# Two-layer trunk: mixed attention, dense FFN, then top-two mixture of experts

A Trainium2 kernel in Tile, and a series of changes to it. Each change is traced through the code, then its result is given.

Layer 0 runs the four attention groups of `mixer` and a dense FFN; layer 1 runs `mixer` again and then `moe`, which ends with the final norm. DMAs on `nc.sync` stream weights into `ring` (in `moe` also into `more`), from which `Split` makes, in `half`, a rounded `hi` on ScalarE and a remainder `lo` on VectorE, and `mm3` forms a product from three matmuls into a PSUM bank of tag `pj`, `sc` or `tp`. `moe` walks 56 steps of eight experts by seven chunks of 512 hidden columns: `up`, `gated`, `turn` and `down`, with `back` after each expert's last chunk. `gather` collects up to 128 tokens per expert, and the block under `tc.If` handles the tokens beyond that. Semaphores follow from tile reads and writes, slots of one tag are granted in the order of first writes, and `after` adds issue-order edges on one engine.

## The inputs

The reference program's inputs, by name, type and shape:

~~~text
x: float32 [1, 256, 1024]
c: float32 [1, 1024]
ada_w: float32 [2, 1024, 6144]
ada_b: float32 [2, 6144]
mix_norm_g: float32 [2, 1024]
ffn_norm_g: float32 [2, 1024]
w_in: float32 [2, 1024, 3016]
w_out: float32 [2, 1024, 1024]
diff_lambda: float32 [2, 4, 32]
diff_norm_g: float32 [2, 64]
mla_q_norm_g: float32 [2, 256]
mla_kv_norm_g: float32 [2, 128]
mla_w_uq: float32 [2, 256, 384]
mla_w_ukv: float32 [2, 128, 512]
band_rel_bias: float32 [2, 4, 257]
ffn_w1: float32 [1, 1024, 2816]
ffn_w3: float32 [1, 1024, 2816]
ffn_w2: float32 [1, 2816, 1024]
moe_router: float32 [1, 1024, 8]
moe_w1: float32 [1, 8, 1024, 3584]
moe_w3: float32 [1, 8, 1024, 3584]
moe_w2: float32 [1, 8, 3584, 1024]
final_norm_g: float32 [1024]
~~~

## The kernel

This version passes the check below. Parts that the changes do not touch are left out, as marked.

~~~python
import math
from contextlib import ExitStack, nullcontext
import numpy as np
import concourse.bass as bass
import concourse.tile as tile
from concourse import mybir
from concourse._compat import with_exitstack
F32 = mybir.dt.float32
F32R = mybir.dt.float32r
BF = mybir.dt.bfloat16
I32 = mybir.dt.int32
U32 = mybir.dt.uint32
AF = mybir.ActivationFunctionType
ALU = mybir.AluOpType
AX = mybir.AxisListType
PSUM = bass.MemoryType.PSUM
P = 128
T = 256
D = 1024
KC = 8
D_IN = 3016
D_FF = 2816
D_FFE = 3584
NE = 8
EPS = 1e-6
NEG = -1.0e30
LOWEST = -3.0e38
S_C, S_MG, S_FG, S_AB, S_QG, S_KG, S_DG, N_S = 0, 8, 24, 40, 136, 140, 142, 144
C_TRI, C_IOTA, C_ALIBI, C_MASK, C_ROPE, N_C = 0, 128, 256, 1280, 1536, 1792
@with_exitstack
def trunk(ctx, tc, I, out):
    nc = tc.nc
    pe, act, dve, pool = nc.tensor, nc.scalar, nc.vector, nc.gpsimd
    const = ctx.enter_context(tc.tile_pool(name="const", bufs=1))
    ring = ctx.enter_context(tc.tile_pool(name="ring", bufs=NRAW))
    half = ctx.enter_context(tc.tile_pool(name="half", bufs=NHALF))
    main = ctx.enter_context(tc.tile_pool(name="main", bufs=1))
    ps = ctx.enter_context(tc.tile_pool(name="ps", bufs=1, space=PSUM))
    def bank(tag):
        return ps.tile([P, 512], F32, name=tag, tag=tag, bufs={"pj": 4, "sc": 2, "tp": 2}[tag])
    act.preload_act_table_set("natural_log_exp_and_others")
    def load(src, a, b):
        raw = ring.tile([P, 2048], F32, name="raw")
        v = raw[:, :a * b].rearrange("p (a b) -> p a b", a=a)
        nc.sync.dma_start(v, src)
        return v
    def after(inst):
        return tc.issue_after(inst.ins) if inst is not None else nullcontext()
    class Split:
        def __init__(self, v, a, b, late=(None, None)):
            self.per = max(1, 1024 // b)
            self.parts = []
            for k in range(0, a, self.per):
                n = min(self.per, a - k)
                hi = half.tile([P, 1024], F32R, name="hi")[:, :n * b].rearrange("p (a b) -> p a b", a=n)
                lo = half.tile([P, 1024], F32R, name="lo")[:, :n * b].rearrange("p (a b) -> p a b", a=n)
                with after(late[1]):
                    act.copy(hi, v[:, k:k + n])
                with after(late[0]):
                    dve.tensor_sub(lo, v[:, k:k + n], hi.bitcast(F32))
                self.parts.append((hi, lo))
        def __call__(self, k, c0, c1):
            hi, lo = self.parts[k // self.per]
            return hi[:, k % self.per, c0:c1], lo[:, k % self.per, c0:c1]
    def load_split(src, a, b, late=(None, None)):
        return Split(load(src, a, b), a, b, late)
    def rows(w, r0, nk, c0, c1):
        return w[r0:r0 + nk * P, c0:c1].rearrange("(k p) n -> p k n", p=P)
    class Acc:
        def __init__(self, tag):
            self.t = bank(tag)
            self.first = True
        def mm(self, o, lhsT, rhs, stop=False):
            pe.matmul(o, lhsT, rhs, start=self.first, stop=stop, skip_group_check=True)
            self.first = False
        def mm3(self, o, s, m, stop=False):
            self.mm(o, s[0], m[0])
            self.mm(o, s[0], m[1])
            self.mm(o, s[1], m[0], stop)
    def put_split(hi, lo, src):
        act.copy(hi, src)
        dve.tensor_sub(lo, src, hi.bitcast(F32))
    sm = const.tile([P, N_S], F32)
    nc.sync.dma_start(sm, I["small"])
    ident = const.tile([P, P], F32)
    nc.sync.dma_start(ident, I["ident"])
    x_raw = load(I["x"].rearrange("b (t p) d -> p (b t) d", p=P), 2, D)
    cz = main.tile([P, KC, T], F32, name="oTl")[:, :, :64]
    dve.memset(cz, 0.0)
    cs = const.tile([P, KC], F32)
    sg = const.tile([P, KC], F32)
# ... lines 92 to 96 left out
    epst = const.tile([P, 1], F32)
    dve.memset(epst, EPS)
    mean = const.tile([P, 1], F32)
    dve.memset(mean, 1.0 / D)
    blocks = const.tile([P, P], F32)
# ... lines 102 to 104 left out
    ident_b = const.tile([P, P], BF)
    dve.tensor_copy(ident_b, ident)
    mods = {l: const.tile([P, 12, 4], F32, name=f"mods{l}") for l in range(2)}
    oz = const.tile([P, 64], F32)
    dve.memset(oz, 0.0)
    dve.memset(oz[:, 32:33], 1.0)
    class Ada:
        def __init__(self, l, chunks, tag):
            self.l, self.chunks, self.tag = l, chunks, tag
            self.todo = [(m, kh) for m in chunks for kh in range(2)]
            self.acc = None
        def load(self):
            m, kh = self.todo.pop(0)
            return m, kh, load(rows(I["ada_w"][self.l], kh * 512, 4, m * 512, m * 512 + 512), 4, 512)
        def add(self, m, z, w, stop):
            first = self.acc is None
            if first:
                self.acc = bank(self.tag)[:, :P]
            i = self.chunks.index(m)
            for j in range(4):
                pe.matmul(self.acc[32 * j:32 * j + 32], z[:, 32 - i:64 - i], w[:, j * P:j * P + P], start=first,
                          stop=stop, skip_group_check=True, tile_position=(0, 32 * j))
        def finish(self):
            l, c = self.l, self.chunks
            e = main.tile([P, 512], F32, name="rs")[:, :P]
            act.copy(e, self.acc)
            t = bank(self.tag)[:, :P]
            pe.transpose(t, e, ident)
            s = slice(c.start, c.stop, c.step)
            b = sm[:, S_AB + 48 * l:S_AB + 48 * l + 48].rearrange("p (m j) -> p m j", j=4)[:, s]
            dve.tensor_add(mods[l][:, s], t.rearrange("p (j i) -> p i j", j=4)[:, :len(c)], b)
        def step(self):
            m, kh, w = self.load()
            for r in range(4):
                self.add(m, cz[:, kh * 4 + r], w[:, r], not self.todo and r == 3)
            if not self.todo:
                self.finish()
    class Beside:
        def __init__(self, chunks):
            self.todo = [(l, m, kh) for l, m in chunks for kh in range(2)]
            self.sums = []
            self.tag = "pj"
        def step(self):
            l, m, kh = self.todo.pop(0)
            w = load(rows(I["ada_w"][l], kh * 512, 4, m * 512, m * 512 + 512), 4, 512)
            if kh == 0:
                if len(self.sums) == 2:
                    self.flush()
                self.sum = main.tile([P, 512], F32, name="ada", bufs=2)
# ... lines 154 to 160 left out
        def flush(self):
            l, m, v = self.sums.pop(0)
            b = bank(self.tag)
            for j in range(4):
                pe.matmul(b[32 * j:32 * j + 32, :P], oz[:, 32:64], v[:, j * P:j * P + P], start=True, stop=True,
                          skip_group_check=True, tile_position=(0, 32 * j))
            act.copy(v[:, :P], b[:, :P])
            pe.transpose(b[:, P:2 * P], v[:, :P], ident)
            a = S_AB + 48 * l + 4 * m
            dve.tensor_add(mods[l][:, m], b[:, P:2 * P:32], sm[:, a:a + 4])
        def upto(self, l, m):
            while self.todo and self.todo[0][:2] < (l, m):
                self.step()
            while self.sums and self.sums[0][:2] < (l, m):
                self.flush()
    beside = Beside([(0, m) for m in range(4, 12)] + [(1, m) for m in range(12)])
    def fill(n=1):
        for _ in range(n):
            if beside.todo:
                beside.step()
    def mod(l, i):
        return mods[l].rearrange("p m j -> p (m j)")[:, 8 * i:8 * i + 8]
    xT = main.tile([P, KC, T], F32, name="xT")
    for t in range(2):
        for g in range(2):
            b = bank("tp").rearrange("p (k f) -> p k f", k=4)
            for k in range(4):
                pe.transpose(b[:, k], x_raw[:, t, (4 * g + k) * P:(4 * g + k + 1) * P], ident)
            dve.tensor_copy(xT[:, 4 * g:4 * g + 4, t * P:(t + 1) * P], b)
    def rsqrt(o, ms, n, f=1.0):
        u = main.tile([P, 2 * T], F32, name="rs")
        y, w = u[:, :n], u[:, T:T + n]
        act.activation(w, ms, AF.Ln, bias=epst, scale=f)
        act.activation(y, w, AF.Exp, scale=-0.5)
        dve.scalar_tensor_tensor(w, ms, EPS / f, y, op0=ALU.add, op1=ALU.mult)
        dve.scalar_tensor_tensor(w, w, -0.5 * f, y, op0=ALU.mult, op1=ALU.mult)
        dve.scalar_tensor_tensor(o, w, 1.5, y, op0=ALU.add, op1=ALU.mult)
    class Stats:
        def __init__(self, nk, tag="tp"):
            self.nk, self.n, self.tag, self.ms = nk, 0, tag, Acc(tag)
        def add(self, x):
            if self.n % 2 == 0:
                self.sq = main.tile([P, 2 * T], F32, name="sq", bufs=2)
            sq = self.sq[:, self.n % 2 * T:][:, :T]
            act.activation(sq, x, AF.Square)
            self.n += 1
            for t in range(2):
                self.ms.mm(self.ms.t[:, t:t + 1], sq[:, t * P:t * P + P], mean, self.n == self.nk)
        def tokens(self):
            o = main.tile([P, 2], F32, name="rtok", bufs=2)
            rsqrt(o, self.ms.t[:, :2], 2, 8.0 / self.nk)
            return o
        def rstd(self, o=None, tag=None):
            o = self.tokens() if o is None else o
            b = bank(tag or self.tag)[:, :T]
            for t in range(2):
                pe.matmul(b[:, t * P:t * P + P], o[:, t:t + 1].to_broadcast([P, P]), ident, start=True, stop=True)
            return b
    def scaled(rstd, dst=None):
        for k in range(KC):
            t = main.tile([P, T], F32, name="hn", bufs=4) if dst is None else dst[:, k]
            dve.tensor_mul(t, xT[:, k], rstd)
            yield t
    def gains(l, gcol, isc):
        A = main.tile([P, 8], F32, name="modA", bufs=2)
        gain(A, l, gcol, isc, 0, 8)
        return A
    def gain(A, l, gcol, isc, a, b):
        return dve.scalar_tensor_tensor(A[:, a:b], mod(l, isc)[:, a:b], 1.0, sm[:, gcol + a:gcol + b], op0=ALU.add,
                                        op1=ALU.mult)
    def modulate(l, gcol, ish, isc, ts, hi, lo, edge, by_parts=False):
        A, B = main.tile([P, 8], F32, name="modA", bufs=2), mod(l, ish)
        for k, t in enumerate(ts):
# ... lines 234 to 237 left out
            u = main.tile([P, T], F32, name="hn", bufs=4)
# ... lines 239 to 243 left out
    def halves():
        return (main.tile([P, KC, T], F32R, name=n) for n in ("hnh", "hnl"))
# ... lines 246 to 248 left out
    xn = main.tile([P, KC, T], F32, name="oTh")
    xn = list(scaled(st.rstd(), xn))
    def run(steps):
        for _ in steps:
            pass
    def ada(chunks):
        a = Ada(0, chunks, "sc")
        while a.todo:
            a.step()
    C = {}
    def constants_in(wk):
        cst = load(I["cst"].rearrange("p (a n) -> p a n", a=1), 1, N_C)[:, 0]
        alibi = wk.tile([P, 4, T], BF, name="alibi")
        dve.tensor_copy(alibi.rearrange("p h s -> p (h s)"), cst[:, C_ALIBI:C_ALIBI + 1024])
        mask = wk.tile([P, T], F32, name="mask")
        dve.tensor_copy(mask, cst[:, C_MASK:C_MASK + T])
        rope = wk.tile([P, T], F32, name="rope")
        dve.tensor_copy(rope, cst[:, C_ROPE:C_ROPE + T])
        tri_b = const.tile([P, P], BF)
        dve.tensor_copy(tri_b, cst[:, C_TRI:C_TRI + P])
        iota = const.tile([P, P], F32)
        dve.tensor_copy(iota, cst[:, C_IOTA:C_IOTA + P])
        ones_b = const.tile([P, P], BF)
        dve.memset(ones_b, 1.0)
        C.update(alibi=alibi, mask=mask, rope=rope, tri_b=tri_b, iota=iota, ones_b=ones_b)
    def mixer(l, wk, ts):
# ... lines 275 to 283 left out
        def hx(k, t0=0, t1=T):
            return hh[:, k, t0:t1], hl[:, k, t0:t1]
# ... lines 286 to 303 left out
        def half2(acc):
            return acc.t.rearrange("p (a n) -> p a n", a=2)
        def v_out(name, acc):
            v = wk.tile([P, 2, 256], F32, name=name)
            act.copy(v, half2(acc))
            return v
        oTh = main.tile([P, KC, T], F32R, name="oTh")
        oTl = main.tile([P, KC, T], F32R, name="oTl")
        def attend(g, qk, ncomp, bias, v, rowed=False, extra=None, coef=None, post=None):
            for qt in range(2):
                n = P * (qt + 1)
                off = P if qt == 0 else 0
                sums = wk.tile([P, 8], F32, name="sums", bufs=2)
# ... lines 317 to 321 left out
                for banks in turns:
# ... lines 323 to 332 left out
                    for (acc, s), js in zip(accs, banks):
                        w = len(js)
                        nm = wk.tile([P, 4], F32, name="nm", bufs=4)[:, :w]
                        pr = wk.tile([P, 512], F32, name="pr", bufs=4)[:, :w * n].rearrange("p (j n) -> p j n", n=n)
# ... lines 337 to 343 left out
                rs = wk.tile([P, 8], F32, name="rsum", bufs=2)
# ... lines 345 to 359 left out
                for sb in range(qt + 1):
# ... lines 361 to 363 left out
                    pt = wk.tile([P, 4, P], F32, name="pt", bufs=2)
# ... lines 365 to 377 left out
        def qk64(q, k):
            def f(acc, o, qt, h, n):
                r = 64 * (h % 2)
                acc.mm(o, q[r:r + 64, h // 2, qt * P:qt * P + P], k[r:r + 64, h // 2, :n], True)
            return f
        def pair(c0, names, scale=1.0):
            aq, ak = Acc("pj"), Acc("pj")
            run(project(c0, c0 + 512, 4, [(aq, half2(aq)[:, 0], "fm", 0), (aq, half2(aq)[:, 1], "fm", 128),
                                      (ak, half2(ak)[:, 0], "fm", 256), (ak, half2(ak)[:, 1], "fm", 384)]))
            k = wk.tile([P, 2, T], F32, name=names[1])
            dve.tensor_copy(k, half2(ak))
            if names[0] is None:
                return aq, k
            q = wk.tile([P, 2, T], F32, name=names[0], tag="qd" if names[0] == "cq" else names[0])
            act.activation(q, half2(aq), AF.Copy, scale=scale)
            return q, k
        def mixed(c0, name, late=()):
            av, aq = Acc("pj"), Acc("pj")
            yield from project(c0, c0 + 512, 4, [(av, half2(av)[:, 0], "tm0", 0), (av, half2(av)[:, 1], "tm1", 0),
                                                 (aq, half2(aq)[:, 0], "fm", 256), (aq, half2(aq)[:, 1], "fm", 384)],
                               late)
            got[name] = v_out(name, av), aq
        def spread(aq, scale):
            for r in range(4):
                act.activation(mq[32 * r:32 * r + 32, r::4, :], half2(aq)[32 * r:32 * r + 32], AF.Copy, scale=scale)
        def masked(qt, j, off, n):
            return mask[:, off:off + n]
# ... lines 405 to 421 left out
        lv = wk.tile([P, 4, 32], F32, name="lv")
# ... lines 423 to 426 left out
        ls = wk.tile([P, 4], F32, name="ls")
# ... lines 428 to 434 left out
        raw = ring.tile([P, 2048], F32, name="raw")[:, :KC * 72].rearrange("p (k n) -> p k n", k=KC)
        nc.sync.dma_start(raw[:, :, :40], rows(w_in, 0, KC, 2208, 2248))
        nc.sync.dma_start(raw[:, :, 40:], rows(w_in, 0, KC, 1152, 1184))
        for k0 in range(0, KC, 4):
            w2_ = []
            for n in ("hi", "lo"):
                w2_.append(half.tile([P, 1024], F32R, name=n)[:, :512].rearrange("p (k n) -> p k n", k=4))
# ... lines 442 to 447 left out
        ki = wk.tile([P, T], F32, name="ki")
        for r in range(4):
            act.copy(ki[32 * r:32 * r + 32], sk.t[:32, :T])
        kw = wk.tile([P, T], F32, name="kr")[:64]
        act.activation(kw, sk.t[:64, :T], AF.Copy, scale=1.0 / 16)
        krs = wk.tile([P, T], F32, name="krs")
        dve.tensor_copy(krs[64:], sk.t[64:, :T])
        wi = wk.tile([P, 2, 8], F32, name="wi")
# ... lines 456 to 460 left out
        def indexer():
            for qt in range(2):
# ... lines 463 to 465 left out
                isc = wk.tile([P, T], F32, name="isc", bufs=2)[:, :n]
                for h0 in range(0, 8, per):
# ... lines 468 to 470 left out
                    rl = wk.tile([P, 512], F32, name="rl", bufs=2).rearrange("p (j n) -> p j n", j=per)
# ... lines 472 to 476 left out
                for i in range(8):
                    m8 = wk.tile([P, 8], F32, name="m8", bufs=2)
                    dve.max(m8, isc)
                    dve.match_replace(isc, m8, isc, LOWEST)
                sl = wk.tile([P, T], F32, name=f"sel{qt}")[:, :n]
                dve.tensor_scalar(sl, isc, -2.0e38, NEG, op0=ALU.is_gt, op1=ALU.mult)
                sel.append(sl)
        def group_c():
            cq, ck = pair(1184, ("cq", "ck"), 0.125)
            def slopes(acc, s, qt, js, off, n):
                acc.mm(s, ident_b, alibi[:, js.start:4:js.step, off:off + n])
            return lambda: attend(2, qk64(cq, ck), 4, lambda qt, j, off, n: sel[qt], cv, rowed=True, extra=slopes)
        def group_d():
            rel = [wk.tile([P, 2, T], F32, name="rel", tag=n) for n in ("qnh", "qnl")]
            for i in range(2):
                nc.sync.dma_start(rel[i], I["rel"][l][:, 2 * i:2 * i + 2])
            dq, dk = pair(2248, ("dq", "dk"), 0.125)
            adv = Acc("pj")
            run(project(2760, 3016, 8, [(adv, half2(adv)[:, 0], "tm0", 0), (adv, half2(adv)[:, 1], "tm1", 0)]))
            vd = v_out("vd", adv)
            return lambda: attend(3, qk64(dq, dk), 4, lambda qt, j, off, n: rel[j // 2][:, j % 2, off:off + n], vd, rowed=True)
        def group_b():
            run(steps_b)
            va, aqd = got["va"]
            qd = wk.tile([P, 2, T], F32, name="qd")
# ... lines 502 to 504 left out
            kvd = wk.tile([P, 1, T], F32, name="kvd")
            act.copy(kvd, half2(ab)[:, 0:1])
            qnh = wk.tile([P, 2, T], F32R, name="qnh")
            qnl = wk.tile([P, 2, T], F32R, name="qnl")
            kvh = wk.tile([P, 1, T], F32R, name="kvh")
            kvl = wk.tile([P, 1, T], F32R, name="kvl")
            qg = wk.tile([P, 2], F32, name="qg")
            dve.tensor_scalar_mul(qg, sm[:, S_QG + 2 * l:S_QG + 2 * l + 2], 96.0 ** -0.5)
            for src, nk, gain, dh, dl in ((qd, 2, qg, qnh, qnl), (kvd, 1, sm[:, S_KG + l:S_KG + l + 1], kvh, kvl)):
# ... lines 514 to 517 left out
                for k in range(nk):
                    u = main.tile([P, T], F32, name="hn", bufs=4)
# ... lines 520 to 522 left out
        def group_b2(qnh, qnl, kvh, kvl):
            wq_raw = load(I["mla_w_uq"][l].rearrange("(k p) n -> p k n", p=P), 2, 384)
            uqh = half.tile([P, 1024], F32R, name="hi").rearrange("p (k h n) -> p k h n", k=2, h=4)
            uql = half.tile([P, 1024], F32R, name="lo").rearrange("p (k h n) -> p k h n", k=2, h=4)
# ... lines 527 to 531 left out
            qb = wk.tile([96, 4, T], F32, name="qb")
            kb = wk.tile([96, 4, T], F32, name="kb")
            def turn(dst, src, nh):
                t1, t2 = (wk.tile([P, 512], F32, name="rl", bufs=2).rearrange("p (h n) -> p h n", h=2) for _ in range(2))
                dve.tensor_mul(t1[64:96, :nh], src[64:96], rope[64:96, None, :].to_broadcast([32, nh, T]))
                dve.tensor_mul(t2[64:96, :nh], src[96:128], rope[96:128, None, :].to_broadcast([32, nh, T]))
                dve.tensor_add(dst, t1[64:96, :nh], t2[64:96, :nh])
            kr = wk.tile([P, T], F32, name="kr")[:, None, :]
# ... lines 540 to 559 left out
            def qk_b(acc, o, qt, h, n):
                acc.mm(o, qb[:, h, qt * P:qt * P + P], kb[:, h, :n], True)
            return lambda: attend(1, qk_b, 4, masked, vb)
        def group_a(va):
            aq, aks = pair(0, (None, "aks"))
            spread(aq, 32.0 ** -0.5)
            def qk_a(acc, o, qt, j, n):
                acc.mm(o, mq[:, j, qt * P:qt * P + P], aks[:, j // 4, :n], True)
            def post_a(ob):
                o2 = wk.tile([P, 512], F32, name="rl", bufs=2)
                sq, r = o2[:, :256], o2[:, 256:]
                act.activation(sq, ob.rearrange("p c n -> p (c n)"), AF.Square)
                ms = bank("tp")[:, :256]
                pe.matmul(ms, blocks, sq, start=True, stop=True)
                rsqrt(r, ms, 256)
                u = wk.tile([P, T], F32, name="isc", bufs=2).rearrange("p (c n) -> p c n", c=2)
                dve.scalar_tensor_tensor(u, ob, dg, r.rearrange("p (c n) -> p c n", c=2), op0=ALU.mult, op1=ALU.mult)
                return u
            return lambda: attend(0, qk_a, 8, lambda qt, j, off, n: alibi[:, j // 2, off:off + n], va, coef=nlam,
                                  post=post_a)
        X = XF[l]
# ... lines 581 to 594 left out
        fill(X[5])
        attend_c()
        return oTh, oTl
    def add_gated(ys, gate, tag):
        st = Stats(KC, tag)
        for k in range(KC):
            dve.scalar_tensor_tensor(xT[:, k], ys[k], gate[:, k:k + 1], xT[:, k], op0=ALU.mult, op1=ALU.add)
            st.add(xT[:, k])
            yield st, k
    def normed(steps):
        for st, _ in steps:
            pass
        return scaled(st.rstd())
    def mix_out(l, oTh, oTl):
        accs = [Acc("pj") for _ in range(4)]
        ys = [accs[k // 2].t[:, (k % 2) * T:(k % 2) * T + T] for k in range(KC)]
        order = [1, 0, 3, 2]
        for i, g in enumerate(order):
            w = load_split(rows(I["w_out"][l], g * 256, 2, 0, D), 2, D)
            for k in range(2):
                for d in range(KC):
                    accs[d // 2].mm3(ys[d], w(k, d * P, d * P + P), (oTh[:, 2 * g + k], oTl[:, 2 * g + k]),
                                     i == 3 and k == 1)
        return add_gated(ys, mod(l, 2), "tp")
    def dense(l, wk, ts):
        (hh, hl), edge = halves(), []
        run(modulate(l, S_FG + 8 * l, 3, 4, ts, hh, hl, edge))
        accs = [Acc(t) for t in ("sc", "sc", "tp", "tp")]
        ys = [accs[k // 2].t[:, (k % 2) * T:(k % 2) * T + T] for k in range(KC)]
        nst = D_FF // 256
        w1, w3, w2 = I["ffn_w1"][0], I["ffn_w3"][0], I["ffn_w2"][0]
        gs = {}
        def hidden(s):
            a = load_split(rows(w1, 0, KC, s * 256, s * 256 + 256), KC, 256)
            b = load_split(rows(w3, 0, KC, s * 256, s * 256 + 256), KC, 256,
                           tuple(edge) if s == 0 else (None, None))
            gs[s] = []
            gh, gl = (wk.tile([P, 2, T], F32R, name="g" + n, tag=n) for n in (("qnh", "qnl"), ("dq", "dk"))[s % 2])
            for f in range(2):
                acc = Acc("pj")
                for i, w in enumerate((a, b)):
                    for k in range(KC):
                        acc.mm3(acc.t[:, i * T:i * T + T], w(k, f * P, f * P + P), (hh[:, k], hl[:, k]), k == KC - 1)
                u = wk.tile([P, 512], F32, name="pr", bufs=4)
                s1, gg = u[:, :T], u[:, T:]
                last = act.activation(s1, acc.t[:, :T], AF.Silu)
                if s == nst - 1 and f == 1:
                    with tc.issue_after(last.ins):
                        act.preload_act_table_set("natural_log_exp_and_others")
                dve.tensor_mul(gg, acc.t[:, T:], s1)
                put_split(gh[:, f], gl[:, f], gg)
                gs[s].append((gh[:, f], gl[:, f]))
        def down(s):
            c = load_split(rows(w2, s * 256, 2, 0, D), 2, D)
            for f in range(2):
                for d in range(KC):
                    accs[d // 2].mm3(ys[d], c(f, d * P, d * P + P), gs[s][f], s == nst - 1 and f == 1)
        hidden(0)
        for s in range(nst):
            if s + 1 < nst:
                hidden(s + 1)
            down(s)
            fill(1 if s > 7 else 2)
        beside.upto(1, 4)
        return add_gated(ys, mod(l, 5), "pj")
    with tc.tile_pool(name="wk", bufs=1) as wk:
        mq = wk.tile([P, 8, T], F32, name="mq")
        dve.memset(mq, 0.0)
        o = mixer(0, wk, xn)
        beside.upto(0, 6)
        ts = normed(mix_out(0, *o))
        beside.upto(0, 10)
        ts = normed(dense(0, wk, ts))
        o = mixer(1, wk, ts)
        beside.upto(1, 6)
    moe(tc, I, out, dict(locals()))
def moe(tc, I, out, L):
    nc = tc.nc
    pe, act, dve, pool = nc.tensor, nc.scalar, nc.vector, nc.gpsimd
    (ring, main, bank, Acc, load, Split, rows, put_split, beside, after, gains, mod, mix_out, o, xT, ident, epst, sm) = (
        L[n] for n in "ring main bank Acc load Split rows put_split beside after gains mod mix_out o xT ident epst sm".split())
    iota, tri_b, ones_b = (L["C"][n] for n in ("iota", "tri_b", "ones_b"))
    NC = D_FFE // 512
    steps = [(e, c) for e in range(NE) for c in range(NC)]
    queue, loaded, turns = [], [], [0]
    def wants(kind, e, c):
        w = I["moe_" + kind][0, e]
        for i in range(2):
            if kind == "w2":
                queue.append((rows(w, c * 512 + i * 256, 2, 0, D), 2, D))
            else:
                queue.append((rows(w, i * 512, 4, c * 512, c * 512 + 512), 4, 512))
    wants("w1", 0, 0)
    wants("w3", 0, 0)
# ... lines 689 to 693 left out
    def ahead(n):
        while len(loaded) < n and queue:
            src, a, b = queue.pop(0)
            if turns[0] % (NRAW + MORE) in BESIDE:
                v = mk.tile([P, 2048], F32, name="more", bufs=MORE).rearrange("p (a b) -> p a b", a=a)
                nc.sync.dma_start(v, src)
            else:
                v = load(src, a, b)
            turns[0] += 1
            loaded.append((v, a, b))
    def take(late=(None, None)):
        ahead(1)
        return Split(*loaded.pop(0), late)
    beside.upto(1, 12)
    with ExitStack() as stack:
        mk = stack.enter_context(tc.tile_pool(name="mk", bufs=1))
        rt = main.tile([P, KC * 32], F32, name="hn", bufs=4).rearrange("p (k n) -> p k n", k=KC)
        nc.sync.dma_start(rt, I["router"])
        A, B = gains(1, S_FG + 8, 4), mod(1, 3)
        lb = bank("sc")[:, :NE]
        for k in range(KC):
            pe.matmul(lb, B[:, k:k + 1].to_broadcast([P, P]), rt[:, k, :NE], start=(k == 0), stop=(k == KC - 1))
        lbs = mk.tile([P, NE], F32, name="lbs")
        dve.tensor_copy(lbs, lb)
        mixed = mix_out(1, *o)
        y = main.tile([P, KC, T], F32, name="oTl")
        lg = bank("tp")[:, :T]
        for st, k in mixed:
            pool.tensor_scalar(y[:, k], xT[:, k], A[:, k:k + 1], 0.0, op0=ALU.mult, op1=ALU.add)
            r = k % 4
            pe.matmul(lg[32 * r:32 * r + 32], rt[:, k], y[:, k], start=(k < 4), stop=(k >= 4), skip_group_check=True,
                      tile_position=(0, 32 * r))
        ahead(NRAW + MORE)
        lge = main.tile([P, T], F32, name="hn", bufs=4)
        act.copy(lge, lg)
        lt = bank("tp")[:, :T].rearrange("p (t q m) -> p t q m", t=2, q=4)
        for t in range(2):
            pe.transpose(lt[:, t].rearrange("p q m -> p (q m)"), lge[:, t * P:t * P + P], ident)
        lo_ = mk.tile([P, 2, NE], F32, name="lo_")
        for t in range(2):
            dve.tensor_reduce(lo_[:, t], lt[:, t].rearrange("p q m -> p m q")[:, :NE], AX.X, ALU.add)
        rtok = st.tokens()
        rstd = st.rstd(rtok, "pj")
        acc = mk.tile([P, 2, D], F32, name="acc")
        for t in range(2):
            for g in range(2):
                b = bank("sc").rearrange("p (k f) -> p k f", k=4)
                for k in range(4):
                    pe.transpose(b[:, k], xT[:, 4 * g + k, t * P:(t + 1) * P], ident)
                act.copy(acc[:, t, g * 512:g * 512 + 512], b.rearrange("p k f -> p (k f)"))
        for t in range(2):
            dve.scalar_tensor_tensor(lo_[:, t], lo_[:, t], rtok[:, t:t + 1], lbs, op0=ALU.mult, op1=ALU.add)
        m8 = mk.tile([P, 2, 8], F32, name="m8")
        ix = mk.tile([P, 2, 8], U32, name="ix")
        ixf = mk.tile([P, 2, 8], F32, name="ixf")
# ... lines 749 to 752 left out
        oh = mk.tile([P, 2, 2, NE], F32, name="oh")
# ... lines 754 to 756 left out
        S = mk.tile([P, 2, NE], F32, name="S")
        dve.tensor_add(S, oh[:, :, 0], oh[:, :, 1])
        Sb = mk.tile([P, 2, NE], BF, name="Sb")
        dve.tensor_copy(Sb, S)
        pp = Acc("tp")
        pv = pp.t[:, :24].rearrange("p (t e) -> p t e", t=3)
        pp.mm(pv[:, 0], tri_b, Sb[:, 0], True)
# ... lines 764 to 767 left out
        pos = mk.tile([P, 3, NE], F32, name="pos")
        dve.tensor_copy(pos, pv)
        most = mk.tile([P, 1], F32, name="most")
        dve.tensor_reduce(most, pos[:, 2], AX.X, ALU.max)
        most_i = mk.tile([P, 1], I32, name="most_i")
        dve.tensor_copy(most_i, most)
        hth = main.tile([P, 2, D], F32R, name="hnh")
        htl = main.tile([P, 2, D], F32R, name="hnl")
        for g in range(2):
            bs = [bank("pj").rearrange("p (k f) -> p k f", k=4) for _ in range(2)]
            for k in range(4):
                u = y[:, 4 * g + k]
                dve.tensor_mul(u, u, rstd)
                act.activation(u, u, AF.Identity, bias=B[:, 4 * g + k:4 * g + k + 1])
                for t in range(2):
                    pe.transpose(bs[t][:, k], u[:, t * P:(t + 1) * P], ident)
            for t in range(2):
                put_split(hth[:, t, g * 512:g * 512 + 512], htl[:, t, g * 512:g * 512 + 512],
                          bs[t].rearrange("p k f -> p (k f)"))
        XG = {}
        def gather(pr):
            hot = main.tile([P, 2, 2, P], F32R, name="rs")
            for e in range(2):
                for t in range(2):
                    dve.tensor_scalar(hot[:, t, e], iota, pos[:, t, 2 * pr + e:2 * pr + e + 1],
                                      S[:, t, 2 * pr + e:2 * pr + e + 1], op0=ALU.is_equal, op1=ALU.mult)
            xs = [main.tile([P, 2, KC, P], F32R, name=("oTh", "oTl", "xT")[(2 * pr + e) % 3]) for e in range(2)]
            done = []
            for k in range(KC):
                a = Acc("tp")
                v = a.t.rearrange("p (i e s) -> p i e s", i=2, e=2)
                for i, src in enumerate((hth, htl)):
                    for t in range(2):
                        a.mm(v[:, i], src[:, t, k * P:k * P + P], hot[:, t], t == 1)
                a = act.copy(xs[0][:, :, k], v[:, :, 0])
                done.append((dve.tensor_copy(xs[1][:, :, k], v[:, :, 1]), a))
            st = mk.tile([P, 2, T], F32, name="st", bufs=2)
            for e in range(2):
                b = bank("tp")[:, :T]
                for t in range(2):
                    pe.transpose(b[:, t * P:t * P + P], hot[:, t, e].bitcast(F32), ident)
                dve.tensor_copy(st[:, e], b)
            for e in range(2):
                XG[2 * pr + e] = xs[e], st[:, e]
            return done
        OE, gfr = {}, []
        def up(e, c, late=((None, None), (None, None))):
            x = XG[e][0]
            a = Acc("pj")
            for kh in range(2):
                ww = take(late[kh])
                for k in range(4):
                    kk = kh * 4 + k
                    a.mm3(a.t, (x[:, 0, kk], x[:, 1, kk]), ww(k, 0, 512), kk == KC - 1)
            return a.t
        def gated(e, c, h1, h3):
            s1 = main.tile([P, 512], F32, name="sq", bufs=2)
            last = act.activation(s1, h1, AF.Silu)
            if (e, c) == steps[-1]:
                with tc.issue_after(last.ins):
                    act.preload_act_table_set("natural_log_exp_and_others")
            dve.tensor_mul(s1, h3, s1)
            return s1
        def turn(g):
            b = bank("tp").rearrange("p (j s) -> p j s", j=4)
            for j in range(4):
                pe.transpose(b[:, j], g[:, j * P:j * P + P], ident)
            gh = mk.tile([P, 4, P], F32R, name="mgh", bufs=2)
            gl = mk.tile([P, 4, P], F32R, name="mgl", bufs=2)
            put_split(gh, gl, b)
            return gh, gl
        def down(e, c, gh, gl):
            if c == 0:
                OE[e] = [Acc("sc"), Acc("sc")]
            oe = OE[e]
            for jh in range(2):
                ww = take()
                for j in range(2):
                    jj = jh * 2 + j
                    for n in range(2):
                        oe[n].mm3(oe[n].t, (gh[:, jj], gl[:, jj]), ww(j, n * 512, n * 512 + 512),
                                  c == NC - 1 and jj == 3)
        def back(e):
            st = XG[e][1]
            os = []
            for n in range(2):
                o = main.tile([P, 512], F32, name="ada", bufs=2)
                for i in range(0, 512, T):
                    dve.tensor_mul(o[:, i:i + T], OE[e][n].t[:, i:i + T], gfr[(n * 512 + i) // T])
                os.append(o)
            for t in range(2):
                for n in range(2):
                    b = bank("tp")
                    pe.matmul(b, st[:, t * P:t * P + P], os[n], start=True, stop=True)
                    d = acc[:, t, n * 512:n * 512 + 512]
                    dve.scalar_tensor_tensor(d, b, G[:, t, e:e + 1], d, op0=ALU.mult, op1=ALU.add)
        def spare_load(src, a, b):
            v = main.tile([P, KC, T], F32, name="oTh").rearrange("p k t -> p (k t)").rearrange("p (a b) -> p a b", a=a)
            nc.sync.dma_start(v, src)
            return v
        def beyond(e, raw):
            x = raw[:, :1024].rearrange("p (k s) -> p k s", k=KC)
            hot = raw[:, 1024:1280].rearrange("p (t s) -> p t s", t=2)
            st = raw[:, 1280:1536]
            for t in range(2):
                at = mk.tile([P, 1], F32, name="bat", bufs=2)
                dve.tensor_scalar_add(at, pos[:, t, e:e + 1], -float(P))
                dve.tensor_scalar(hot[:, t], iota, at, S[:, t, e:e + 1], op0=ALU.is_equal, op1=ALU.mult)
            b = bank("tp")[:, :T]
            for t in range(2):
                pe.transpose(b[:, t * P:t * P + P], hot[:, t], ident)
            dve.tensor_copy(st, b)
            for k in range(KC):
                a = Acc("tp")
                for i, src in enumerate((hth, htl)):
                    for t in range(2):
                        a.mm(a.t[:, :P], src[:, t, k * P:k * P + P].bitcast(F32), hot[:, t], i == 1 and t == 1)
                dve.tensor_copy(x[:, k], a.t[:, :P])
            oe = [Acc("sc"), Acc("sc")]
            for c in range(NC):
                hs = []
                for w in (I["moe_w1"][0, e], I["moe_w3"][0, e]):
                    a = Acc("pj")
                    for kh in range(2):
                        ww = spare_load(rows(w, kh * 512, 4, c * 512, c * 512 + 512), 4, 512)
                        for k in range(4):
                            a.mm(a.t, x[:, kh * 4 + k], ww[:, k], kh == 1 and k == 3)
                    hs.append(a.t)
                s1 = raw[:, 1536:]
                act.activation(s1, hs[0], AF.Silu)
                dve.tensor_mul(s1, hs[1], s1)
                b = bank("tp").rearrange("p (j s) -> p j s", j=4)
                for j in range(4):
                    pe.transpose(b[:, j], s1[:, j * P:j * P + P], ident)
                gT = mk.tile([P, 4, P], F32, name="mgh", bufs=2)
                act.copy(gT, b)
                for jh in range(2):
                    ww = spare_load(rows(I["moe_w2"][0, e], c * 512 + jh * 256, 2, 0, D), 2, D)
                    for j in range(2):
                        for n in range(2):
                            oe[n].mm(oe[n].t, gT[:, jh * 2 + j], ww[:, j, n * 512:n * 512 + 512],
                                     c == NC - 1 and jh == 1 and j == 1)
            for n in range(2):
                o = main.tile([P, 512], F32, name="ada", bufs=2)
                for i in range(0, 512, T):
                    dve.tensor_mul(o[:, i:i + T], oe[n].t[:, i:i + T], gfr[(n * 512 + i) // T])
                for t in range(2):
                    a = Acc("tp")
                    a.mm(a.t, st[:, t * P:t * P + P], o, True)
                    d = acc[:, t, n * 512:n * 512 + 512]
                    dve.scalar_tensor_tensor(d, a.t, G[:, t, e:e + 1], d, op0=ALU.mult, op1=ALU.add)
        done = gather(0)
        with after(done[3][0]):
            gt = mk.tile([P, 2, 2], F32, name="gt")
# ... lines 922 to 926 left out
            G = mk.tile([P, 2, NE], F32, name="G")
            for t in range(2):
                dve.tensor_scalar(G[:, t], oh[:, t, 0], gt[:, t, 0:1], None, op0=ALU.mult)
                dve.scalar_tensor_tensor(G[:, t], oh[:, t, 1], gt[:, t, 1:2], G[:, t], op0=ALU.mult, op1=ALU.add)
        h1 = up(0, 0, ((None, None), done[EARLY[0]]))
        h3 = up(0, 0, (done[EARLY[1]], done[EARLY[2]]))
        g = gated(0, 0, h1, h3)
        for i, (e, c) in enumerate(steps):
            if i == 2:
                for q in range(4):
                    b = bank("tp")[:, :T]
                    for k in range(2):
                        pe.transpose(b[:, k * P:k * P + P], mod(1, 5)[:, 2 * q + k:2 * q + k + 1].to_broadcast([P, P]),
                                     ident)
                    gfr.append(main.tile([P, T], F32, name="hn", bufs=4))
                    act.copy(gfr[q], b)
            if e % 2 == 1 and c == 3 and e + 1 < NE:
                gather(e // 2 + 1)
            if i + 1 < len(steps):
                h1 = up(*steps[i + 1])
            gT = turn(g)
            if i + 1 < len(steps):
                g = gated(*steps[i + 1], h1, up(*steps[i + 1]))
            down(e, c, *gT)
            if c == NC - 1:
                back(e)
            if (e, c) == (3, NC - 1):
                ahead(5)
                many = nc.values_load(most_i[0:1, 0:1], min_val=0, max_val=T)
                with tc.If(many > P):
                    room = ring.tile([P, 2048], F32, name="raw")
                    for x in range(NE):
                        beyond(x, room)
        fg = ring.tile([P, 2048], F32, name="raw")[:, :D]
        fgi = I["final_norm_g"]
        nc.sync.dma_start(fg, bass.AP(tensor=fgi.tensor, offset=fgi.offset, ap=[[0, P], [1, D]]))
        for t in range(2):
            fo = ring.tile([P, 2048], F32, name="raw")
            sq, o = fo[:, :D], fo[:, D:]
            fs = mk.tile([P, 4], F32, name="fs", bufs=2)
            ss, v, y, z = (fs[:, i:i + 1] for i in range(4))
            act.activation(sq, acc[:, t], AF.Square, accum_out=ss)
            dve.tensor_scalar(v, ss, 1.0 / D, EPS, op0=ALU.mult, op1=ALU.add)
            act.activation(y, v, AF.Ln)
            act.activation(y, y, AF.Exp, scale=-0.5)
            dve.tensor_mul(z, v, y)
            dve.tensor_mul(z, z, y)
            dve.tensor_scalar(z, z, -0.5, 1.5, op0=ALU.mult, op1=ALU.add)
            dve.tensor_mul(z, z, y)
            for n in range(0, D, 512):
                dve.scalar_tensor_tensor(o[:, n:n + 512], acc[:, t, n:n + 512], z, fg[:, n:n + 512], op0=ALU.mult,
                                         op1=ALU.mult)
                nc.sync.dma_start(out[0, t * P:t * P + P, n:n + 512], o[:, n:n + 512])
EDGE = 2
XF = (0,1,0,0,0,0), (0,0,0,0,0,0)
FILLS = 1, 1
EARLY = 1, 3, 5
MORE = 6
BESIDE = (6, 7, 8, 9, 10, 11)
NRAW = 6
NHALF = 4
def hidden():
    return (np.arange(P)[:, None] < 64) & (np.arange(T)[None, :] >= 192)
# ... lines 990 to 1007 left out
def kernel(**inputs):
# ... lines 1009 to 1011 left out
    def cols(v):
        return v.reshape(-1, P).T
# ... lines 1014 to 1029 left out
    aps = {n: nc.dram_tensor(f"in_{n}_dram", v.shape, mybir.dt.from_np(v.dtype), kind="ExternalInput").ap()
           for n, v in arrays.items()}
    out = nc.dram_tensor("out_0_dram", (1, T, D), F32, kind="ExternalOutput").ap()
# ... lines 1033 to 1037 left out
~~~

## The check

Each version is built for the chip and then run in the instruction-level simulator with its race detector on. The run must end, and the outputs must be finite and agree with the reference within bounds. A version can fail by a data race (a PSUM bank conflict among them), a semaphore race, a deadlock, NaN or inf, wrong values, a read of memory that it has not written, or a refusal by the build. The simulator fills memory that was never written with NaN and refuses most reads of bytes that still belong to an earlier tile. Tile gives a tile its slot at its first write; tiles of one tag take their slots in the order in which the code first writes them, while other ready work may be reordered; a deadlock over slots is found when the kernel is built.

## Change 1, to the kernel above

~~~diff
--- before.py
+++ after.py
@@ -893,7 +893,7 @@
                         for k in range(4):
                             a.mm(a.t, x[:, kh * 4 + k], ww[:, k], kh == 1 and k == 3)
                     hs.append(a.t)
-                s1 = raw[:, 1536:]
+                s1 = main.tile([P, 512], F32, name="sq", bufs=2)
                 act.activation(s1, hs[0], AF.Silu)
                 dve.tensor_mul(s1, hs[1], s1)
                 b = bank("tp").rearrange("p (j s) -> p j s", j=4)
~~~

The change gives `s1` in `beyond` its own `main` tile of tag `sq` for every expert and chunk, in place of the columns `raw[:, 1536:]`. Two things are to be checked: whether each `s1` can get an `sq` slot while `g`, written by `gated` before `tc.If` and read by `turn` after it, holds one, and whether each `s1` is fully transposed before its slot is rewritten.

At `i == 27` the loop calls `gated(*steps[i + 1], h1, up(*steps[i + 1]))` for step (4, 0), then `down` and `back` for expert 3, then reaches `tc.If`. The resulting `g` is a tile of tag `sq`, which has two slots. It is next read by the transposes of `turn(g)` at `i == 28`, behind the block. The block is scheduled as one unit and starts only when the slots its body uses are free. Its body now writes 8 × 7 = 56 `s1` tiles, which rotate over both `sq` slots: two are needed, one is free.

The held slot cannot be released first. `turn` writes into `bank("tp")`, and `beyond` writes its own `tp` banks earlier in the code; tiles of one tag are first written in code order. So the block waits for the slot of `g`, `g` waits for `turn`, and `turn` waits for the block.

Inside the body the second place holds, since a slot is released only after the four transposes of its `s1`. The circle exists at build time, whatever `many` holds.

Verdict: it deadlocks.

Result: the version deadlocked.

~~~text
DeadlockException: Deadlock detected!
Tile more_14980 (needed by I-14981, InstDMACopy from kernel.py::699) is waiting for a slot of tag 'more' (without tag= or offset=, a tile's tag is its name) of pool 'mk' (bufs=6); all of that tag's slots are held by more_11307, more_11309, more_11311, more_14757, more_14780, more_14802.
Tile hi_14692 (needed by I-14694, InstTensorCopy from kernel.py::58) is waiting for a slot of tag 'hi' (without tag= or offset=, a tile's tag is its name) of pool 'half' (bufs=4); all of that tag's slots are held by hi_14642, hi_14646, hi_14662, hi_14666.
[cut]
~~~

## Change 2, to the kernel above

~~~diff
--- before.py
+++ after.py
@@ -202,7 +202,7 @@
             if self.n % 2 == 0:
                 self.sq = main.tile([P, 2 * T], F32, name="sq", bufs=2)
             sq = self.sq[:, self.n % 2 * T:][:, :T]
-            act.activation(sq, x, AF.Square)
+            self.last = act.activation(sq, x, AF.Square)
             self.n += 1
             for t in range(2):
                 self.ms.mm(self.ms.t[:, t:t + 1], sq[:, t * P:t * P + P], mean, self.n == self.nk)
@@ -832,8 +832,8 @@
             b = bank("tp").rearrange("p (j s) -> p j s", j=4)
             for j in range(4):
                 pe.transpose(b[:, j], g[:, j * P:j * P + P], ident)
-            gh = mk.tile([P, 4, P], F32R, name="mgh", bufs=2)
-            gl = mk.tile([P, 4, P], F32R, name="mgl", bufs=2)
+            gh = mk.tile([P, 4, P], F32R, name="mgh", bufs=MG)
+            gl = mk.tile([P, 4, P], F32R, name="mgl", bufs=MG)
             put_split(gh, gl, b)
             return gh, gl
         def down(e, c, gh, gl):
@@ -899,7 +899,7 @@
                 b = bank("tp").rearrange("p (j s) -> p j s", j=4)
                 for j in range(4):
                     pe.transpose(b[:, j], s1[:, j * P:j * P + P], ident)
-                gT = mk.tile([P, 4, P], F32, name="mgh", bufs=2)
+                gT = mk.tile([P, 4, P], F32, name="mgh", bufs=MG)
                 act.copy(gT, b)
                 for jh in range(2):
                     ww = spare_load(rows(I["moe_w2"][0, e], c * 512 + jh * 256, 2, 0, D), 2, D)
@@ -928,7 +928,7 @@
             for t in range(2):
                 dve.tensor_scalar(G[:, t], oh[:, t, 0], gt[:, t, 0:1], None, op0=ALU.mult)
                 dve.scalar_tensor_tensor(G[:, t], oh[:, t, 1], gt[:, t, 1:2], G[:, t], op0=ALU.mult, op1=ALU.add)
-        h1 = up(0, 0, ((None, None), done[EARLY[0]]))
+        h1 = up(0, 0, ((None, None), (None, st.last if EARLY[0] is None else done[EARLY[0]])))
         h3 = up(0, 0, (done[EARLY[1]], done[EARLY[2]]))
         g = gated(0, 0, h1, h3)
         for i, (e, c) in enumerate(steps):
@@ -980,7 +980,8 @@
 EDGE = 2
 XF = (0,1,0,0,0,0), (0,0,0,0,0,0)
 FILLS = 1, 1
-EARLY = 1, 3, 5
+EARLY = None, 3, 5
+MG = 1
 MORE = 6
 BESIDE = (6, 7, 8, 9, 10, 11)
 NRAW = 6
~~~

The change cuts `mgh` and `mgl` from two buffers to one, and orders the `hi` copies of one early `Split` after the last `Square` of `Stats` instead of a copy from `gather`. Two things are to be checked: whether each `gh` and `gl` is last read by `down` before the next `turn` or `beyond` writes that slot, and whether the early `hi` copy can get its slot without blocking work that `gather` needs.

In iteration i, `turn(g)` writes `gh` and `gl`, and `down(e, c, *gT)` reads them in 2 × 2 × 2 `mm3` calls, 24 matmuls. The next `turn` stands in iteration i + 1. The `up` and `gated` between `turn` and `down` use `ring`, `more`, `half`, `pj` and `sq`, so `down` never waits for a second `mgh` slot. Before `tc.If`, `down` of (3, 6) has read its pair, and the waiting `g` of (4, 0) lies in `sq`. In `beyond`, eight matmuls read each `gT` before the next chunk's `act.copy(gT, b)`. All `mgh` tiles say `bufs=MG`, so one slot serves writer and reader in turn.

The first `up(0, 0, ...)` makes two `Split`s of two `hi` tiles each, all four `hi` slots of `half`. The second one's copies follow `st.last`; both are ScalarE instructions. That `Square` reads `xT[:, 7]`, which depends on the last `mix_out` matmuls, so the earlier `hi` tiles drain without this copy.

`gather` writes `rs`, `oTh`, `oTl`, `tp` and `st`, and no `half` tile. It finishes with all four `hi` slots held; the matmuls of `up` then read `XG[0]` and free them.

Verdict: it passes the check.

Result: the version passed the check.

## Change 3, to the kernel above

~~~diff
--- before.py
+++ after.py
@@ -715,10 +715,9 @@
             pe.matmul(lb, B[:, k:k + 1].to_broadcast([P, P]), rt[:, k, :NE], start=(k == 0), stop=(k == KC - 1))
         lbs = mk.tile([P, NE], F32, name="lbs")
         dve.tensor_copy(lbs, lb)
-        mixed = mix_out(1, *o)
         y = main.tile([P, KC, T], F32, name="oTl")
         lg = bank("tp")[:, :T]
-        for st, k in mixed:
+        for st, k in mix_out(1, *o):
             pool.tensor_scalar(y[:, k], xT[:, k], A[:, k:k + 1], 0.0, op0=ALU.mult, op1=ALU.add)
             r = k % 4
             pe.matmul(lg[32 * r:32 * r + 32], rt[:, k], y[:, k], start=(k < 4), stop=(k >= 4), skip_group_check=True,
@@ -865,7 +864,8 @@
             v = main.tile([P, KC, T], F32, name="oTh").rearrange("p k t -> p (k t)").rearrange("p (a b) -> p a b", a=a)
             nc.sync.dma_start(v, src)
             return v
-        def beyond(e, raw):
+        def beyond(e):
+            raw = ring.tile([P, 2048], F32, name="raw")
             x = raw[:, :1024].rearrange("p (k s) -> p k s", k=KC)
             hot = raw[:, 1024:1280].rearrange("p (t s) -> p t s", t=2)
             st = raw[:, 1280:1536]
@@ -954,9 +954,8 @@
                 ahead(5)
                 many = nc.values_load(most_i[0:1, 0:1], min_val=0, max_val=T)
                 with tc.If(many > P):
-                    room = ring.tile([P, 2048], F32, name="raw")
                     for x in range(NE):
-                        beyond(x, room)
+                        beyond(x)
         fg = ring.tile([P, 2048], F32, name="raw")[:, :D]
         fgi = I["final_norm_g"]
         nc.sync.dma_start(fg, bass.AP(tensor=fgi.tensor, offset=fgi.offset, ap=[[0, P], [1, D]]))
~~~

The change calls `mix_out` in the loop header, after `y` and `lg` are declared, and gives each call of `beyond` its own `raw` tile. Two things are to be checked: whether every `raw` in `beyond` can get a `ring` slot inside `tc.If` beside the loads held from `ahead(5)`, and whether `mix_out` finishes reading the old `oTl` before `y` is first written.

Each `up` and each `down` takes two loads. Before the block, 29 steps have had two `up` calls and 28 a `down`: 29 × 4 + 28 × 2 = 172 loads. So `ahead(5)` issues turns 172 to 176, which modulo 12 are 4, 5, 6, 7 and 8: two in `ring`, three in `more`. The next `up` takes the two `ring` loads first. Their `Split`s fill four `hi` and four `lo` slots, which the matmuls of `down` for (3, 6) free before the block. These copies touch no tile of the body, so they go ahead of it and release both `ring` slots. The eight `raw` tiles of the body rotate over six slots, and all six are free. Later `ring` loads come after those tiles in code order.

`y` gets its slot at its first write, `pool.tensor_scalar(y[:, k], ...)`, not at its declaration. The loop header calls `mix_out` once, and it emits 4 × 2 × 8 `mm3` calls before returning its generator. Those matmuls read the old `oTl`; the tag has one slot, so the write of `y` waits for them.

Verdict: it passes the check.

Result: the version passed the check.

## Change 4, on top of change 3

~~~diff
--- before.py
+++ after.py
@@ -980,8 +980,8 @@
 XF = (0,1,0,0,0,0), (0,0,0,0,0,0)
 FILLS = 1, 1
 EARLY = 1, 3, 5
-MORE = 6
-BESIDE = (6, 7, 8, 9, 10, 11)
+MORE = 3
+BESIDE=(6,7,8)
 NRAW = 6
 NHALF = 4
 def hidden():
~~~

The change lowers `MORE` from six to three and shortens `BESIDE` to match, so that expert weight loads rotate over nine buffers instead of twelve. Two things are to be checked: whether the loads that `ahead(5)` holds across `tc.If` leave a `ring` slot for `raw` in each `beyond`, and whether every `more` slot is released by its `Split` before a later load needs it.

Before the block, `up` has run twice for 29 steps and `down` once for 28, two loads each: 29 × 4 + 28 × 2 = 172. `ahead(5)` issues turns 172 to 176. The period is now 6 + 3 = 9, so they fall on residues 1 to 5. None is in `BESIDE`, and all five loads go to `ring`. The block is scheduled as one unit, and its eight `raw` tiles rotate over all six `ring` slots, so it starts only with six free.

The `Split`s of turns 172 and 173 can go ahead and release two slots, but they take two `hi` tiles each, the whole of `NHALF`. Turn 174 then needs a fifth `hi`. The four are freed by the matmuls of `up(4, 1)`, which write an `Acc("pj")` that stands behind the `pj` banks of `beyond` in code order. Turns 174 to 176 keep three `ring` slots: the block waits for them, they wait for `hi`, `hi` waits for `up`, and `up` waits for the block.

The `more` slots fail only in consequence: turns 177 to 179 fill all three, and their `Split`s queue for `hi` behind turn 174.

Verdict: it deadlocks.

Result: the version deadlocked.

~~~text
DeadlockException: Deadlock detected!
Tile more_14931 (needed by I-14932, InstDMACopy from kernel.py::699) is waiting for a slot of tag 'more' (without tag= or offset=, a tile's tag is its name) of pool 'mk' (bufs=3); all of that tag's slots are held by more_14708, more_14731, more_14753.
Tile hi_14643 (needed by I-14645, InstTensorCopy from kernel.py::58) is waiting for a slot of tag 'hi' (without tag= or offset=, a tile's tag is its name) of pool 'half' (bufs=4); all of that tag's slots are held by hi_14593, hi_14597, hi_14613, hi_14617.
[cut]
~~~

## Change 5, on top of change 2

~~~diff
--- before.py
+++ after.py
@@ -595,17 +595,18 @@
         fill(X[5])
         attend_c()
         return oTh, oTl
-    def add_gated(ys, gate, tag):
-        st = Stats(KC, tag)
+    def add_gated(ys, gate, tag=None):
+        st = Stats(KC, tag) if tag else None
         for k in range(KC):
             dve.scalar_tensor_tensor(xT[:, k], ys[k], gate[:, k:k + 1], xT[:, k], op0=ALU.mult, op1=ALU.add)
-            st.add(xT[:, k])
+            if tag:
+                st.add(xT[:, k])
             yield st, k
     def normed(steps):
         for st, _ in steps:
             pass
         return scaled(st.rstd())
-    def mix_out(l, oTh, oTl):
+    def mix_out(l, oTh, oTl, tag=None):
         accs = [Acc("pj") for _ in range(4)]
         ys = [accs[k // 2].t[:, (k % 2) * T:(k % 2) * T + T] for k in range(KC)]
         order = [1, 0, 3, 2]
@@ -671,8 +672,8 @@
 def moe(tc, I, out, L):
     nc = tc.nc
     pe, act, dve, pool = nc.tensor, nc.scalar, nc.vector, nc.gpsimd
-    (ring, main, bank, Acc, load, Split, rows, put_split, beside, after, gains, mod, mix_out, o, xT, ident, epst, sm) = (
-        L[n] for n in "ring main bank Acc load Split rows put_split beside after gains mod mix_out o xT ident epst sm".split())
+    (rsqrt, ring, main, bank, Acc, load, Split, rows, put_split, beside, after, gains, mod, mix_out, o, xT, ident, epst, sm) = (
+        L[n] for n in "rsqrt ring main bank Acc load Split rows put_split beside after gains mod mix_out o xT ident epst sm".split())
     iota, tri_b, ones_b = (L["C"][n] for n in ("iota", "tri_b", "ones_b"))
     NC = D_FFE // 512
     steps = [(e, c) for e in range(NE) for c in range(NC)]
@@ -715,14 +716,38 @@
             pe.matmul(lb, B[:, k:k + 1].to_broadcast([P, P]), rt[:, k, :NE], start=(k == 0), stop=(k == KC - 1))
         lbs = mk.tile([P, NE], F32, name="lbs")
         dve.tensor_copy(lbs, lb)
+        shift = []
+        for g in range(2):
+            b = bank("sc").rearrange("p (k f) -> p k f", k=4)
+            for k in range(4):
+                pe.transpose(b[:, k], B[:, 4 * g + k:4 * g + k + 1].to_broadcast([P, P]), ident)
+            shift.append(mk.tile([P, 512], F32, name="st", bufs=2))
+            act.copy(shift[g], b.rearrange("p k f -> p (k f)"))
         mixed = mix_out(1, *o)
         y = main.tile([P, KC, T], F32, name="oTl")
         lg = bank("tp")[:, :T]
-        for st, k in mixed:
+        acc = mk.tile([P, 2, D], F32, name="acc")
+        ss = mk.tile([P, 2, 2], F32, name="ss")
+        yt = {}
+        for _, k in mixed:
             pool.tensor_scalar(y[:, k], xT[:, k], A[:, k:k + 1], 0.0, op0=ALU.mult, op1=ALU.add)
             r = k % 4
             pe.matmul(lg[32 * r:32 * r + 32], rt[:, k], y[:, k], start=(k < 4), stop=(k >= 4), skip_group_check=True,
                       tile_position=(0, 32 * r))
+            if r == 3:
+                g = k // 4
+                for t in range(2):
+                    b = bank("sc")
+                    for j in range(4):
+                        pe.transpose(b[:, j * P:j * P + P], xT[:, 4 * g + j, t * P:(t + 1) * P], ident)
+                    sq = main.tile([P, 512], F32, name="sq", bufs=2)
+                    last = act.activation(sq, b, AF.Square, accum_out=ss[:, t, g:g + 1])
+                    dve.tensor_copy(acc[:, t, g * 512:g * 512 + 512], b)
+        for g in range(2):
+            for t in range(2):
+                yt[g, t] = b = bank("pj")
+                for j in range(4):
+                    pe.transpose(b[:, j * P:j * P + P], y[:, 4 * g + j, t * P:(t + 1) * P], ident)
         ahead(NRAW + MORE)
         lge = main.tile([P, T], F32, name="hn", bufs=4)
         act.copy(lge, lg)
@@ -730,17 +755,12 @@
         for t in range(2):
             pe.transpose(lt[:, t].rearrange("p q m -> p (q m)"), lge[:, t * P:t * P + P], ident)
         lo_ = mk.tile([P, 2, NE], F32, name="lo_")
+        ms = mk.tile([P, 2], F32, name="ms")
+        dve.tensor_add(ms, ss[:, :, 0], ss[:, :, 1])
+        rtok = main.tile([P, 2], F32, name="rtok", bufs=2)
+        rsqrt(rtok, ms, 2, 1.0 / D)
         for t in range(2):
             dve.tensor_reduce(lo_[:, t], lt[:, t].rearrange("p q m -> p m q")[:, :NE], AX.X, ALU.add)
-        rtok = st.tokens()
-        rstd = st.rstd(rtok, "pj")
-        acc = mk.tile([P, 2, D], F32, name="acc")
-        for t in range(2):
-            for g in range(2):
-                b = bank("sc").rearrange("p (k f) -> p k f", k=4)
-                for k in range(4):
-                    pe.transpose(b[:, k], xT[:, 4 * g + k, t * P:(t + 1) * P], ident)
-                act.copy(acc[:, t, g * 512:g * 512 + 512], b.rearrange("p k f -> p (k f)"))
         for t in range(2):
             dve.scalar_tensor_tensor(lo_[:, t], lo_[:, t], rtok[:, t:t + 1], lbs, op0=ALU.mult, op1=ALU.add)
         m8 = mk.tile([P, 2, 8], F32, name="m8")
@@ -774,16 +794,12 @@
         hth = main.tile([P, 2, D], F32R, name="hnh")
         htl = main.tile([P, 2, D], F32R, name="hnl")
         for g in range(2):
-            bs = [bank("pj").rearrange("p (k f) -> p k f", k=4) for _ in range(2)]
-            for k in range(4):
-                u = y[:, 4 * g + k]
-                dve.tensor_mul(u, u, rstd)
-                act.activation(u, u, AF.Identity, bias=B[:, 4 * g + k:4 * g + k + 1])
-                for t in range(2):
-                    pe.transpose(bs[t][:, k], u[:, t * P:(t + 1) * P], ident)
             for t in range(2):
-                put_split(hth[:, t, g * 512:g * 512 + 512], htl[:, t, g * 512:g * 512 + 512],
-                          bs[t].rearrange("p k f -> p (k f)"))
+                u = main.tile([P, 512], F32, name="sq", bufs=2)
+                hi, lo = (h[:, t, g * 512:g * 512 + 512] for h in (hth, htl))
+                dve.scalar_tensor_tensor(u, yt[g, t], rtok[:, t:t + 1], shift[g], op0=ALU.mult, op1=ALU.add)
+                act.copy(hi, u)
+                (pool if (g, t) in HPOOL else dve).tensor_sub(lo, u, hi.bitcast(F32))
         XG = {}
         def gather(pr):
             hot = main.tile([P, 2, 2, P], F32R, name="rs")
@@ -928,7 +944,7 @@
             for t in range(2):
                 dve.tensor_scalar(G[:, t], oh[:, t, 0], gt[:, t, 0:1], None, op0=ALU.mult)
                 dve.scalar_tensor_tensor(G[:, t], oh[:, t, 1], gt[:, t, 1:2], G[:, t], op0=ALU.mult, op1=ALU.add)
-        h1 = up(0, 0, ((None, None), (None, st.last if EARLY[0] is None else done[EARLY[0]])))
+        h1 = up(0, 0, ((None, None), (None, last if EARLY[0] is None else done[EARLY[0]])))
         h3 = up(0, 0, (done[EARLY[1]], done[EARLY[2]]))
         g = gated(0, 0, h1, h3)
         for i, (e, c) in enumerate(steps):
@@ -982,6 +998,7 @@
 FILLS = 1, 1
 EARLY = None, 3, 5
 MG = 1
+HPOOL = (0, 1), (1, 1)
 MORE = 6
 BESIDE = (6, 7, 8, 9, 10, 11)
 NRAW = 6
~~~

The change transposes the scaled activations before normalising them, takes token statistics from `ss`, and applies `rtok` and `shift` per token when writing `hth` and `htl`. Two things are to be checked: whether the four `pj` banks of `yt` stay intact until read without blocking work needed first, and whether `Stats`, the new squares and `u` can share the two `sq` slots in order.

`add_gated` reads the four `pj` banks of `mix_out` through k = 7, and in code order the transposes that write `yt` into four `pj` banks come after; each takes a slot only once its reads are done. Each is read by `dve.scalar_tensor_tensor(u, yt[g, t], rtok[:, t:t + 1], shift[g], ...)`. Its other inputs wait for no later `pj` bank: `rtok` comes from `ss` through `rsqrt` in `rs`, while `shift` and the squares of `xT` pass through `sc`. That leaves the two `tp` banks to `Stats` and `lg`. `up(0, 0, ...)` asks for `pj` after the four reads. So `yt` stays intact and holds back nothing it depends on.

The `sq` tiles are written in the order two of `Stats`, two squares, two of `Stats`, two squares, four `u`. A `Stats` tile is read by the `mean` matmuls inside `st.add`, a square's elementwise output has no reader, and a `u` is read by `act.copy(hi, u)` and one `tensor_sub`. None waits for a later `sq` tile, so two slots suffice.

For `HPOOL` the subtraction runs on GPSIMD, which cannot access PSUM (the Trainium skill, "PSUM — Partial Sum Buffer"); `u`, `hi` and `lo` are all in SBUF.

Verdict: it passes the check.

Result: the version passed the check.

## Change 6, on top of change 3

~~~diff
--- before.py
+++ after.py
@@ -715,9 +715,10 @@
             pe.matmul(lb, B[:, k:k + 1].to_broadcast([P, P]), rt[:, k, :NE], start=(k == 0), stop=(k == KC - 1))
         lbs = mk.tile([P, NE], F32, name="lbs")
         dve.tensor_copy(lbs, lb)
+        mixed = mix_out(1, *o)
         y = main.tile([P, KC, T], F32, name="oTl")
         lg = bank("tp")[:, :T]
-        for st, k in mix_out(1, *o):
+        for st, k in mixed:
             pool.tensor_scalar(y[:, k], xT[:, k], A[:, k:k + 1], 0.0, op0=ALU.mult, op1=ALU.add)
             r = k % 4
             pe.matmul(lg[32 * r:32 * r + 32], rt[:, k], y[:, k], start=(k < 4), stop=(k >= 4), skip_group_check=True,
@@ -893,7 +894,7 @@
                         for k in range(4):
                             a.mm(a.t, x[:, kh * 4 + k], ww[:, k], kh == 1 and k == 3)
                     hs.append(a.t)
-                s1 = raw[:, 1536:]
+                s1 = main.tile([P, 512], F32, name="sq", bufs=2)
                 act.activation(s1, hs[0], AF.Silu)
                 dve.tensor_mul(s1, hs[1], s1)
                 b = bank("tp").rearrange("p (j s) -> p j s", j=4)
~~~

The change calls `mix_out` before `y` is declared again, and moves `s1` in `beyond` from columns of `raw` to a `main` tile of tag `sq`. Two things are to be checked: whether every `s1` can get an `sq` slot inside `tc.If` while `g` awaits `turn` after it, and whether each `beyond` can get its `raw` slot beside the loads from `ahead(5)`.

A new `s1` tile is made for each chunk, so the block's body now holds 8 × 7 = 56 tiles of tag `sq`, and these rotate over the tag's two slots. The block under `tc.If` is scheduled as one unit and needs both slots free to start. At `i == 27`, ahead of the block, `gated` for step (4, 0) has written `g` into one of them. The transposes that read it belong to `turn(g)` at `i == 28`. They write a `tp` bank, and `beyond` writes `tp` banks earlier in the code, so by the first-write order of one tag `turn` must follow the block. One slot is free and two are needed: block waits for `g`, `g` for `turn`, `turn` for the block.

For `raw`, `ahead(5)` follows 29 × 4 + 28 × 2 = 172 takes. Turns 172 to 176 modulo 12 are 4 to 8, so two loads sit in `ring`. Their `Split`s fit the four `hi` and four `lo` slots ahead of the block and release them, leaving six slots for the eight `raw` tiles. That place holds; the `sq` circle alone deadlocks the build.

Verdict: it deadlocks.

Result: the version deadlocked.

~~~text
DeadlockException: Deadlock detected!
Tile more_14987 (needed by I-14988, InstDMACopy from kernel.py::699) is waiting for a slot of tag 'more' (without tag= or offset=, a tile's tag is its name) of pool 'mk' (bufs=6); all of that tag's slots are held by more_11307, more_11309, more_11311, more_14764, more_14787, more_14809.
Tile hi_14699 (needed by I-14701, InstTensorCopy from kernel.py::58) is waiting for a slot of tag 'hi' (without tag= or offset=, a tile's tag is its name) of pool 'half' (bufs=4); all of that tag's slots are held by hi_14649, hi_14653, hi_14669, hi_14673.
[cut]
~~~
